# A change to a kernel

A Trainium2 kernel in raw Bass. Each change is traced through the code before it is run; then its result is given, and at the end why.

## The inputs

From the reference program:

~~~python
D_MODEL = 2048
BATCH = 1
SEQ = 256
DEPTH = 2
GRID_W = 64
CTX_LEN = 256
HEAD_DIM = 128
A_Q_HEADS = 8
A_KV_HEADS = 2
B_Q_HEADS = 8
B_KV_HEADS = 2
WINDOW = 128
ATTN_BLOCK = 128
ROPE_THETA = 10000.0
AXIS_DIM = HEAD_DIM // 2
Q_WIDTH = (A_Q_HEADS + B_Q_HEADS) * HEAD_DIM
KV_WIDTH = (A_KV_HEADS + B_KV_HEADS) * HEAD_DIM
ATTN_IN_WIDTH = Q_WIDTH + 2 * KV_WIDTH
HYENA_ORDER = 2
HYENA_IN_WIDTH = (HYENA_ORDER + 1) * D_MODEL
SHORT_CONV = 3
FILTER_EMB = 33
FILTER_HIDDEN = 64
DECAY_TARGET = 1e-2
FAST_DECAY_PCT = 0.3
SLOW_DECAY_PCT = 1.5
MAX_DECAY = math.log(DECAY_TARGET) / FAST_DECAY_PCT
MIN_DECAY = math.log(DECAY_TARGET) / SLOW_DECAY_PCT
D_FF = 4 * D_MODEL
N_MOD = 6
N_ATTN_LAYERS = (DEPTH + 1) // 2
N_HYENA_LAYERS = DEPTH // 2
EPS = 1e-6
kernel_name = 'hybrid_swa_axial_hyena_dit_block'
_drawn_inputs = setup_inputs
def setup_inputs(seed: int = 0) -> dict:
    key = jax.random.key(seed)
    ks = iter(jax.random.split(key, 40))
    def nrm(shape, scale):
        return scale * jax.random.normal(next(ks), shape, jnp.float32)
    D = D_MODEL
    NA = N_ATTN_LAYERS
    NH = N_HYENA_LAYERS
    return {
        'x': nrm((BATCH, SEQ, D), 1.0),
        'c': nrm((BATCH, D), 1.0),
        'ctx': nrm((BATCH, CTX_LEN, D), 1.0),
        'c_ctx': nrm((D,), 1.0),
        'mod_w': nrm((DEPTH, D, N_MOD * D), 0.5 * D ** -0.5),
        'mod_b': nrm((DEPTH, N_MOD * D), 0.01),
        'norm_mix_g': 1.0 + nrm((DEPTH, D), 0.02),
        'norm_mlp_g': 1.0 + nrm((DEPTH, D), 0.02),
        'attn_w_in': nrm((NA, D, ATTN_IN_WIDTH), D ** -0.5),
        'attn_w_out': nrm((NA, Q_WIDTH, D), Q_WIDTH ** -0.5),
        'attn_sink': nrm((NA, A_Q_HEADS), 1.0),
        'attn_q_norm': 1.0 + nrm((NA, HEAD_DIM), 0.02),
        'attn_k_norm': 1.0 + nrm((NA, HEAD_DIM), 0.02),
        'hy_w_in': nrm((NH, D, HYENA_IN_WIDTH), D ** -0.5),
        'hy_b_in': nrm((NH, HYENA_IN_WIDTH), 0.01),
        'hy_conv_w': nrm((NH, SHORT_CONV, HYENA_IN_WIDTH), SHORT_CONV ** -0.5),
        'hy_conv_b': nrm((NH, HYENA_IN_WIDTH), 0.01),
        'hy_f_w1': nrm((NH, FILTER_EMB, FILTER_HIDDEN), FILTER_EMB ** -0.5),
        'hy_f_b1': nrm((NH, FILTER_HIDDEN), 0.1),
        'hy_f_freq1': 1.0 + nrm((NH, FILTER_HIDDEN), 0.02),
        'hy_f_w2': nrm((NH, FILTER_HIDDEN, FILTER_HIDDEN), FILTER_HIDDEN ** -0.5),
        'hy_f_b2': nrm((NH, FILTER_HIDDEN), 0.1),
        'hy_f_freq2': 1.0 + nrm((NH, FILTER_HIDDEN), 0.02),
        'hy_f_w3': nrm((NH, FILTER_HIDDEN, HYENA_ORDER * D), FILTER_HIDDEN ** -0.5),
        'hy_skip': nrm((NH, HYENA_ORDER, D), 0.5),
        'hy_w_out': nrm((NH, D, D), D ** -0.5),
        'hy_b_out': nrm((NH, D), 0.01),
        'mlp_w1': nrm((DEPTH, D, D_FF), D ** -0.5),
        'mlp_w2': nrm((DEPTH, D_FF, D), D_FF ** -0.5),
        'final_g': 1.0 + nrm((D,), 0.02),
    }
def setup_inputs(seed=0):
    import zlib
    import numpy as np
    out = dict(_drawn_inputs(seed))
    spreads = {}
    factors = {'norm_mix_g': 2.884,
     'norm_mlp_g': 4.523,
     'attn_sink': 64.0,
     'attn_q_norm': 8.0,
     'attn_k_norm': 8.0,
     'hy_b_in': 12.164,
     'hy_conv_b': 12.977,
     'hy_f_freq1': 4.704,
     'hy_f_freq2': 5.087,
     'hy_b_out': 200.0,
     'final_g': 24.79}
    for name, (base, spread) in spreads.items():
        noise = np.random.default_rng([zlib.crc32(name.encode()), seed]).standard_normal(out[name].shape)
        drawn = base * np.exp(spread * noise) if base else spread * noise
        out[name] = jnp.asarray(drawn.astype(out[name].dtype))
    for name, factor in factors.items():
        out[name] = (out[name] * factor).astype(out[name].dtype)
    return out
~~~

## The kernel

This version passes the check below. Parts that the changes do not touch are left out, as marked.

~~~python
import math
from contextlib import ExitStack
import numpy as np
import concourse.bass as bass
from concourse import mybir
P = 128
D = 2048
TOK = 256
KB = D // P
D_FF = 4 * D
GRID_W = 64
HEAD = 128
THETA = 10000.0
WINDOW = 128
EPS = 1e-6
QSCALE = HEAD ** -0.5
HEADS = 16
A_HEADS = 8
KV_HEADS = 4
# ... lines 20 to 27 left out
UNIT_KB = 4
UNIT_COLS = 256
SLAB = 1024
RING = 4
PE_SLABS = (1, 4, 7, 10, 12, 14)
# ... lines 33 to 39 left out
ds = bass.ds
VECS = {}
# ... lines 42 to 53 stand in the diff
    swap = np.zeros((P, P), f32)
    for m in range(P):
        swap[m ^ 32, m] = 1.0
    tok = np.arange(TOK)
    inv = THETA ** (-np.arange(0, HEAD // 2, 2, dtype=f32) / f32(HEAD // 2))
    ang = np.empty((P, TOK), f32)
    for m in range(P):
        pos = (tok // GRID_W if m < HEAD // 2 else tok % GRID_W).astype(f32)
        ang[m] = pos * f32(inv[m % 32])
    sign = np.where((np.arange(P) // 32) % 2 == 0, -1.0, 1.0)[:, None]
# ... lines 64 to 71 stand in the diff
    fwd = np.concatenate([np.cos(th), -np.sin(th)], 1).reshape(2, P, 2 * NFREQ).transpose(1, 0, 2)
    n = np.arange(TOK)[None] + TOK // 2
    ph = np.pi * (np.arange(NFREQ)[:, None] + 0.5) * n / TOK
# ... lines 75 to 85 left out
def build(nc, a):
    stack = ExitStack()
    def sem(name):
        return stack.enter_context(nc.semaphore(name))
    def sb(name, shape, dt=F32, scope=None):
        return (scope or stack).enter_context(nc.sbuf_tensor(name, shape, dt))
    with stack:
# ... lines 93 to 97 left out
        silu = sb("silu", [P, 2 * KB])
        silu_e = sb("silu_e", [P, 2 * KB])
        gain = sb("gain", [P, 2 * KB])
# ... lines 101 to 111 stand in the diff
        w_lo = sb("w_lo", [P, RING, UNIT_KB, UNIT_COLS], F32R)
        slab = sb("slab", [P, RING, SLAB])
        acc = sb("acc", [P, 2, SLAB])
        lo_sum = sb("lo_sum", [P, 2, 2, TOK])
        sum_sb = sb("sum_sb", [P, 2, 2, TOK])
        with ExitStack() as early:
# ... lines 118 to 127 left out
            acc_odd = sb("acc_odd", [P, 2, SLAB], scope=s)
            rows = sb("rows", [2, SLAB], scope=s)
            sum_sq = sb("sum_sq", [P, 4, 2 * TOK], scope=s)
# ... lines 131 to 143 stand in the diff
            hm = sb("hm", [P, 2, 4, TOK], scope=s)
            sq = sb("sq", [P, 2, 4, TOK], scope=s)
            rn = [sb(n, [P, 2 * TOK], scope=s) for n in ("rn_a", "rn_r", "rn_y")]
            rn.append(rn[1])
            xc = sb("xc", [P, KB, TOK], scope=s)
# ... lines 149 to 159 stand in the diff
            h_spec = sb("h_spec", [P, 4, 512], scope=s)
            y_spec = sb("y_spec", [P, 2, 4, 256], scope=s)
            fwd = sb("fwd", [P, 2, 2 * NFREQ], scope=s)
            back = sb("back", [P, 4, TOK], scope=s)
        ps = stack.enter_context(nc.psum_tensor("ps", [P, 8, 512], F32))
        spec_dram = nc.dram_tensor("spec_dram", (8, P, 4, 512), F32, kind="Internal").ap()
# ... lines 166 to 172 stand in the diff
        in_fw, in_w1, in_feats, in_fwd0 = sem("in_fw"), sem("in_w1"), sem("in_feats"), sem("in_fwd0")
        in_rope = sem("in_rope")
# ... lines 175 to 178 left out
        slab_landed = [sem(f"slab_landed{j}") for j in range(RING)]
# ... lines 180 to 182 left out
        slabs_used, acc_ready = sem("slabs_used"), sem("acc_ready")
# ... lines 184 to 190 left out
        tables = sem("tables")
# ... lines 192 to 201 left out
        k_swapped, k_v, k_squared, kq_sums, k_spread = (sem(n) for n in (
            "k_swapped", "k_v", "k_squared", "kq_sums", "k_spread"))
# ... lines 204 to 210 stand in the diff
            "turned", "tok_ready", "z_spec", "spec_v", "y_back"))
        conv_v = [sem("conv_v0"), sem("conv_v1")]
# ... lines 213 to 218 left out
        M_Q = 0
        M_KV, M_ATT = M_Q + 8, M_Q + 12
# ... lines 221 to 225 left out
        FIN_Q, FIN_KV, FIN_ATT, FIN_OUT, FIN_MLP0 = 1, 2, 3, 4, 5
# ... lines 227 to 229 left out
        class Slabs:
            def __init__(self, layer, halves, per, m4, first_kb=0):
                self.layer, self.halves, self.per, self.m4, self.kb0 = layer, halves, per, m4, first_kb
            def each(self, i, j0, n):
                nh = len(self.halves)
                for j in range(j0, j0 + n):
                    kb = self.kb0 + i * (self.per // nh) + j // nh
                    first = isinstance(kb, int) and kb == 0
                    yield j % RING, self.m4 + i * (self.per // RING) + j // RING, kb, j % nh, self.halves[j % nh], first
        def sp_slabs(e, sl, i, j0, n):
            for slot, m4, kb, _, h, _ in sl.each(i, j0, n):
                e.wait_ge(slabs_used, 4 * m4 + slot + 1)
                e.dma_start(slab[:, slot, :], a["mod_w"][sl.layer, ds(kb * P, P), ds(h * SLAB, SLAB)]
                            ).then_inc(slab_landed[slot], 16)
# ... lines 244 to 294 left out
        def dve_slabs(e, sl, i, j0, n):
            for slot, m4, kb, ac, _, first in sl.each(i, j0, n):
                e.wait_ge(slab_landed[slot], 16 * (m4 + 1))
                scale = silu[:, ds(kb, 1)]
                if first:
                    e.tensor_scalar(acc[:, ac], slab[:, slot], scale, None, ALU.mult).then_inc(slabs_used, 1)
                else:
                    e.wait_ge(slabs_used, 4 * m4 + slot + 5 - len(sl.halves))
                    e.scalar_tensor_tensor(acc[:, ac], slab[:, slot], scale, acc[:, ac],
                                           ALU.mult, ALU.add).then_inc(slabs_used, 1)
        def dve_finish(e, fin, dests):
            e.wait_ge(mod_cols, fin + 1)
            for h in range(len(dests)):
                ins = e.tensor_reduce(mod_part[:, h], ps[:, 4 + 2 * h:6 + 2 * h, :].rearrange("p a (b k) -> p (a b) k", k=P),
                                      AX.X, ALU.add)
            ins.then_inc(mod_summed, 1)
            e.wait_ge(mod_summed, fin + 1)
            for h, at in enumerate(dests):
                ins = e.tensor_tensor(mod[:, ds(at, half)], mod_part[:, h], vec("mod_b", at, half), ALU.add)
            ins.then_inc(mod_ready, 1)
            e.wait_ge(mod_ready, fin + 2)
# ... lines 316 to 498 left out
        def dve_rsqrt(e, r, sums, n, scale, eps, out, *waits, temps=(rs_a, rs_r, rs_y, rs_t)):
            for w in waits:
                e.wait_ge(*w)
            A, R, Y, Tm = (t[:, 0:n] for t in temps)
            e.tensor_scalar(A, sums, scale, eps, ALU.mult, ALU.add).then_inc(rs_v, 1)
            e.wait_ge(rs_v, 6 * r + 1)
            e.reciprocal(R, A).then_inc(rs_v, 1)
            e.wait_ge(rs_root, r + 1)
            e.tensor_tensor(Tm, Y, Y, ALU.mult).then_inc(rs_v, 1)
            e.wait_ge(rs_v, 6 * r + 3)
            e.tensor_tensor(Tm, Tm, A, ALU.mult).then_inc(rs_v, 1)
            e.wait_ge(rs_v, 6 * r + 4)
            e.tensor_scalar(Tm, Tm, -0.5, 1.5, ALU.mult, ALU.add).then_inc(rs_v, 1)
            e.wait_ge(rs_v, 6 * r + 5)
            e.tensor_tensor(out, Y, Tm, ALU.mult).then_inc(rs_v, 1)
            e.wait_ge(rs_v, 6 * r + 6)
# ... lines 515 to 522 left out
        def dve_normalise(e, k, src, gains_ap, shift_ap, c):
# ... lines 524 to 531 left out
            for kk in range(4):
                kb = ds(4 * c + kk, 1)
                if shift_ap is None:
                    ins = e.tensor_scalar(h[:, kk], h[:, kk], gains_ap[:, kb], None, ALU.mult)
                else:
                    ins = e.tensor_scalar(h[:, kk], h[:, kk], gains_ap[:, kb], shift_ap[:, kb],
                                          ALU.mult, ALU.add)
            ins.then_inc(normed, 1)
        def dve_norm_lo(e, k, dst, c):
            e.wait_ge(norm_hi, 4 * k + c + 1)
            e.tensor_tensor(dst[:, ds(4 * c, 4), TOK:2 * TOK], norm_part(k, c),
                            dst[:, ds(4 * c, 4), 0:TOK].bitcast(F32), ALU.subtract).then_inc(norm_ready, 1)
        def act_norm_hi(e, k, dst, c):
            e.wait_ge(normed, 8 * k + 2 * c + 2)
            e.activation(dst[:, ds(4 * c, 4), 0:TOK], norm_part(k, c), ACT.Copy).then_inc(norm_hi, 1)
        def dve_gain(e, n, dst, scale_cols, g):
            e.scalar_tensor_tensor(dst, scale_cols, 1.0, g, ALU.add, ALU.mult).then_inc(gains, 1)
            e.wait_ge(gains, n)
        def mods(layer, s_):
            return mod[:, (layer * N_MOD + s_) * KB:(layer * N_MOD + s_ + 1) * KB]
        NORM_X = (0, x, gain[:, 0:KB], mods(0, 0), lat)
# ... lines 553 to 561 stand in the diff
            return Slabs(1, [2 * q_ - 1 + down], 4, M_MLP0 + 8 * q_ + 4 * down)
        def sl_hy(c):
            return Slabs(1, [7 + c], 4, M_HY + 4 * c)
        SL_HOUT = Slabs(1, [11], 4, M_HOUT)
        HB = SLAB // P
        def mod_col(layer, half_):
            return layer * N_MOD * KB + half_ * HB
# ... lines 569 to 573 left out
        def _(e):
# ... lines 575 to 577 left out
            e.dma_start(const[:], a["const"]).then_inc(in_const, 16)
            e.dma_start(fwd0[:], a["fwd"]).then_inc(in_fwd0, 16)
            e.wait_ge(started, 1)
            with e.Fori(0, 2) as cc:
                for par in range(2):
                    c = 2 * cc + par
                    for j in range(16):
# ... lines 585 to 593 left out
                        if j in (4, 7):
                            name, dst, signal = (("x", x, in_x), ("ctx", xc, in_ctx))[j // 7]
                            e.dma_start(dst[:, ds(4 * c, 4), :], a[name][:, ds(4 * c, 4), :]).then_inc(signal, 16)
            for j in range(START_RING):
                e.wait_ge(start_free[j], 4 * 2 + 1)
            sp_call(e, T_Q, 4, a["attn_w_in"], 0, 0, SL_Q)
# ... lines 600 to 607 stand in the diff
                sp_call(e, T + 4, 4, a[f"mlp_w2_{layer}"], q_ * D, 0, sl_down)
            mlp(0, T_MLP0, 0, SL_UP0, sl_mlp0(0, 1))
            with e.Fori(1, w_ff) as q_:
# ... lines 611 to 629 left out
        @block.tensor
# ... lines 631 to 637 stand in the diff
            e.wait_ge(in_feats, 16)
# ... lines 639 to 644 left out
            e.wait_ge(in_const, 16)
            def pe_slab(c, r):
                j = PE_SLABS[r]
                e.wait_ge(start_landed[j % START_RING], 16 * (2 * c + j // START_RING + 1))
                pair = silu[:].rearrange("p (w k) -> p w k", w=2)[:, :, j]
                for b in range(2):
                    mm = e.matmul(ps[0:2, 4 + b, :], pair, start_slot(j)[:, b * 512:(b + 1) * 512],
                                  start=(r == 0), stop=(r == len(PE_SLABS) - 1))
                mm.then_inc(start_free[j % START_RING], 1)
            with e.Fori(0, 2) as cc:
                for par in range(2):
# ... lines 656 to 690 left out
                    for b in range(half):
                        mm = e.transpose(ps[:, 0, 2 * b:2 * b + 2], rows[:, b * P:(b + 1) * P], ident[0:2, 0:2])
                    mm.then_inc(start_turned, 1)
            e.wait_ge(sq_summed, 10)
            for c in range(4):
                mm = e.matmul(ps[:, 1, :], ones[:], sum_sq[:, c, :], start=(c == 0), stop=(c == 3))
            mm.then_inc(square_sums, 8)
# ... lines 698 to 706 left out
            e.wait_ge(mod_ready, FIN_KV + 2)
            for h in range(KV_HEADS):
                for tb in range(4):
# ... lines 710 to 718 stand in the diff
                for c in range(4):
                    e.wait_ge(k_squared, h + 1)
                    tb = (h * 4 + c) % 8
                    mm = e.matmul(ps[:, 6, tb:tb + 1], k_sq[:, 2 * h + c // 2, (c % 2) * P:(c % 2 + 1) * P],
                                  ones[:, 0:1], start=True, stop=True)
            mm.then_inc(kq_sums, 1)
            for hp in range(4):
                e.wait_ge(k_squared, 3 + hp)
                if hp == 0:
                    e.wait_ge(rs_v, 6 * 2 + 1)
                for h in range(2):
                    for tb in range(2):
                        col = (2 * hp + h) * 2 + tb
                        mm = e.matmul(ps[:, 6, 16 + col:17 + col], k_sq[:, 2 * (hp % 2) + h, tb * P:(tb + 1) * P],
                                      ones[:, 0:1], start=True, stop=True)
                mm.then_inc(kq_sums, 1)
            e.wait_ge(rs_v, 6 * 2 + 6)
            e.wait_ge(v_ready, 4)
            for h in range(2):
                for c in range(4):
                    mm = e.matmul(ps[:, h, c * P:(c + 1) * P], rs_k[:, 4 * h + c:4 * h + c + 1].to_broadcast([P, P]),
# ... lines 740 to 780 stand in the diff
                pe_iter(e, T_OUT + i, alt, lambda j: (head_ready, 2 + HEADS))
# ... lines 782 to 798 left out
            with e.Fori(0, 4) as c:
                for k in range(3):
                    pe_iter(e, T_HY + 3 * c + k, lat, lambda j: (norm_ready, 13 + j))
                def turn(o, hf):
                    if o == 0:
                        e.wait_ge(tapped, 4 * (3 * c + 3))
                    else:
                        e.wait_ge(conv_v[hf], 6 * c + 3)
                    for tb in range(2):
                        for fb in range(2):
                            mm = e.transpose(ps[:, hf, tb * 256 + fb * P:tb * 256 + (fb + 1) * P],
                                             u[:, 0, 2 * hf + fb, tb * P:(tb + 1) * P], ident)
                    mm.then_inc(turned, 1)
# ... lines 812 to 850 left out
        def _(e):
# ... lines 852 to 859 stand in the diff
            e.activation(hid_1[:], hid_a[:], ACT.Sin).then_inc(hid_sin, 1)
            e.wait_ge(hid_v, 14)
            e.activation(hid_2[:], hid_a[:], ACT.Sin).then_inc(hid_sin, 1)
            with e.Fori(0, 4) as c:
                for o in range(2):
                    e.wait_ge(spec_stored, 16 * (2 * c + o + 1))
                    for f in range(4):
                        e.wait_ge(spec_mm, 4 * (2 * c + o) + f + 1)
                        e.activation(spec[:, f], ps[:, 2 + f % 2, :], ACT.Copy).then_inc(spec_copied, 1)
                        if f == 0:
                            for b in range(4):
                                turned_taps = ps[:, 6 + b // 2, (b % 2) * TOK:(b % 2 + 1) * TOK]
                                e.activation(turned_taps, turned_taps, ACT.Square,
                                             accum_out=tap_sums[:, ds(o * KB + 4 * c + b, 1)])
# ... lines 874 to 876 left out
                    if o == 0:
                        e.wait_ge(sq_summed, 2 * c + 2)
                        for k, (src, landed) in enumerate(((x, in_x), (xc, in_ctx))):
                            e.wait_ge(landed, 16 * (c + 1))
                            e.activation(sq[:, k], src[:, ds(4 * c, 4), :], ACT.Square).then_inc(squares, 1)
                e.activation(rows[:].rearrange("w (b n) -> w b n", b=2), ps[0:2, 4:6, :], ACT.Copy).then_inc(rows_copied, 1)
# ... lines 883 to 889 left out
            for h in range(2):
                e.wait_ge(psum_free, 2 * (T_KV + 2))
                e.activation(k_sq[:, 2 * h:2 * h + 2, :].rearrange("p a t -> p (a t)"), kt[:, 2 + h, :],
                             ACT.Square).then_inc(k_squared, 1)
            for hp in range(4):
                e.wait_ge(kq_sums, 1 if hp < 2 else hp)
                e.activation(k_sq[:, 2 * (hp % 2):2 * (hp % 2) + 2, :], q[:, A_HEADS + 2 * hp:A_HEADS + 2 * hp + 2, :],
                             ACT.Square).then_inc(k_squared, 1)
            for h in range(KV_HEADS):
                e.wait_ge(vt_turned, h + 1)
# ... lines 900 to 940 stand in the diff
                norm = NORM_MLP[layer] if prev is None else None
# ... lines 942 to 961 left out
            with e.Fori(0, 4) as c:
# ... lines 963 to 972 left out
                for hf in range(2):
                    e.wait_ge(conv_v[hf], 6 * c + 6)
                    e.activation(alt[:, ds(4 * c + 2 * hf, 2), 0:TOK], u[:, 0, 2 * hf:2 * hf + 2], ACT.Copy).then_inc(z_hi, 1)
# ... lines 976 to 984 left out
        def _(e):
            e.sem_inc(split_ready, 8)
            e.sem_inc(psum_free, 2)
            e.sem_inc(slabs_used, 4)
            for j in range(START_RING):
                e.sem_inc(start_free[j], 1)
            e.sem_inc(mod_ready, 1)
            e.sem_inc(taps_ready, 4)
# ... lines 993 to 1002 stand in the diff
            e.tensor_scalar(silu_e[:], silu_e[:], 1.0, None, ALU.add).then_inc(silu_v, 1)
            e.wait_ge(silu_v, 1)
            e.reciprocal(silu[:], silu_e[:]).then_inc(silu_v, 1)
            e.wait_ge(silu_v, 2)
            e.tensor_tensor(silu[:], silu[:], vec("c", 0, 2 * KB), ALU.mult).then_inc(silu_v, 1)
            def hidden_arg(n, b, fr):
                e.wait_ge(hid_mm, n + 1)
                e.tensor_scalar(hid_a[:], ps[0:HID, n, 0:TOK], b, fr, ALU.add, ALU.mult).then_inc(hid_v, 1)
                e.wait_ge(hid_v, 7 * n + 1)
                e.tensor_scalar(hid_k[:], hid_a[:], 1.0 / (2.0 * math.pi), MAGIC, ALU.mult, ALU.add).then_inc(hid_v, 1)
                e.wait_ge(hid_v, 7 * n + 2)
                e.tensor_scalar(hid_k[:], hid_k[:], MAGIC, None, ALU.subtract).then_inc(hid_v, 1)
                parts = [6.28125, 0.0019340515136718750]
                parts.append(2.0 * math.pi - sum(parts))
                for m, part in enumerate(parts):
                    e.wait_ge(hid_v, 7 * n + 3 + m)
                    e.scalar_tensor_tensor(hid_a[:], hid_k[:], -part, hid_a[:], ALU.mult, ALU.add).then_inc(hid_v, 1)
# ... lines 1020 to 1025 left out
            with e.Fori(0, 2) as cc:
                for par in range(2):
# ... lines 1028 to 1055 left out
                    for w in range(2):
                        ins = e.tensor_reduce(mod_part[:, w], ps[:, 4 + 2 * w:6 + 2 * w, :].rearrange(
                            "p a (b k) -> p (a b) k", k=P), AX.X, ALU.add)
                    ins.then_inc(silu_v, 1)
                    e.wait_ge(silu_v, 4 + c)
                    e.tensor_tensor(start_part[:, :, ds(half * c, half)], mod_part[:],
                                    ps[:, 0, 0:2 * half].rearrange("p (b w) -> p w b", w=2), ALU.add).then_inc(start_summed, 1)
            e.wait_ge(start_summed, 5)
            for w, dst in enumerate((mod, mod_ctx)):
                ins = e.tensor_tensor(dst[:, 0:2 * KB], start_part[:, w], vec("mod_b", 0, 2 * KB), ALU.add)
            ins.then_inc(mod_ready, 1)
            e.sem_inc(mod_summed, 1)
# ... lines 1068 to 1071 left out
            dve_gain(e, 2, gain[:, KB:2 * KB], mod_ctx[:, KB:2 * KB], vec("mix_g", 0, KB))
            r = dve_call(e, T_Q, 4, None, Queries, SL_Q, None, NORM_X)
            dve_finish(e, FIN_Q, [mod_col(0, 4), mod_col(0, 5)])
            dve_iter(e, T_KV, r, KeysValues(kt), 0, SL_KV)
# ... lines 1076 to 1091 stand in the diff
                e.tensor_tensor(dst, dst, q_sin[:], ALU.add).then_inc(done, 1)
# ... lines 1093 to 1179 stand in the diff
            dve_finish(e, FIN_OUT, [mod_col(0, 7), mod_col(0, 10)])
            dve_rsqrt(e, 4, ps[:, 6, 0:TOK], TOK, 1.0 / D, EPS, rs_tok[:, 0:TOK], (square_sums, 12), temps=rn)
# ... lines 1182 to 1197 left out
            e.tensor_tensor(gate_bias[:], mods(1, 2), vec("b_out", 0, KB), ALU.mult)
# ... lines 1199 to 1281 left out
def kernel(**inputs):
# ... lines 1283 to 1288 left out
    arrays["ctx"] = feature_major(i["ctx"][0])
    arrays["vecs"] = np.ascontiguousarray(np.concatenate([
# ... lines 1291 to 1297 stand in the diff
        f_w1, i["hy_f_w2"][0], i["hy_f_b1"].T, i["hy_f_freq1"].T, i["hy_f_b2"].T, i["hy_f_freq2"].T], 1))
    arrays["w3"] = i["hy_f_w3"][0].reshape(HID, 2, D)
# ... lines 1300 to 1312 left out
~~~

## The check

Each version is built for the chip and then run in the instruction-level simulator with its race detector on. The run must end, and the outputs must be finite and agree with the reference within bounds. A version can fail by a data race, a semaphore race, a deadlock, NaN or inf, wrong values, a read of memory that it has not written, or a refusal by the build. The simulator fills memory that was never written with NaN and refuses most reads of bytes that still belong to an earlier tile.

## Change 1, to the kernel above

~~~diff
--- before.py
+++ after.py
@@ -42,12 +42,13 @@
 _at = 0
 for _name, _n in (("c", KB), ("c_ctx", KB), ("mod_b", 2 * N_MOD * KB), ("mix_g", 2 * KB), ("mlp_g", 2 * KB),
                   ("final_g", KB), ("b_in", 3 * KB), ("conv_w", 9 * KB), ("conv_b", 3 * KB), ("skip", 2 * KB),
-                  ("b_out", KB), ("q_norm", 1), ("k_norm", 1), ("sink", A_HEADS)):
+                  ("b_out", KB), ("q_norm", 1), ("k_norm", 1), ("sink", HEADS)):
     VECS[_name] = _at
     _at += _n
 N_VECS = _at
 IDENT, SWAP, N_CONST = 0, P, 2 * P
-COS, SIN, MASK, N_ROPE = 0, TOK, 2 * TOK, 3 * TOK
+COS, SIN, MASK, N_ROPE = 0, TOK, 2 * TOK, 2 * TOK + KV_HEADS * 2 * P
+NO_SINK = -1e30
 def constants():
     f32 = np.float32
     ident = np.eye(P, dtype=f32)
@@ -64,8 +65,9 @@
     q = np.arange(P)[:, None]
     k = np.arange(P)[None]
     mask = np.stack([np.where(k + P - q <= WINDOW, 0.0, -1e30), np.where(q + P - k <= WINDOW, 0.0, -1e30)], 1)
+    mask = np.concatenate([mask, mask, 0.0 * mask, 0.0 * mask], 1)
     const = np.concatenate([ident, swap], 1)
-    rope = np.concatenate([np.cos(ang), np.sin(ang) * sign, mask.reshape(P, 2 * P)], 1)
+    rope = np.concatenate([np.cos(ang), np.sin(ang) * sign, mask.reshape(P, KV_HEADS * 2 * P)], 1)
     t = np.arange(TOK)[:, None]
     f = np.arange(NFREQ)[None] + 0.5
     th = np.pi * f * t / TOK
@@ -101,11 +103,12 @@
         gate_bias = sb("gate_bias", [P, KB])
         ones = sb("ones", [P, P])
         mod_part = sb("mod_part", [P, 2, SLAB // P])
-        neg_sink = sb("neg_sink", [P, A_HEADS])
+        neg_sink = sb("neg_sink", [P, HEADS])
+        sm = sb("sm", [P, 2, 4])
         rs_a, rs_r = sb("rs_a", [P, 32]), sb("rs_r", [P, 32])
         rs_y, rs_t = sb("rs_y", [P, 32]), sb("rs_t", [P, 32])
         tap_sums = sb("tap_sums", [P, 2 * KB])
-        rs_k, rs_q = sb("rs_k", [P, 8]), sb("rs_q", [P, 16])
+        rs_k, rs_q = sb("rs_k", [P, 8]), sb("rs_q", [P, 2 * HEADS])
         rs_filter = sb("rs_filter", [P, 32])
         raw = sb("raw", [P, RING, UNIT_KB, UNIT_COLS])
         w_hi = sb("w_hi", [P, RING, UNIT_KB, UNIT_COLS], F32R)
@@ -131,13 +134,13 @@
             fwd0 = sb("fwd0", [P, 2, 2 * NFREQ], scope=s)
         with ExitStack() as mid:
             s = mid
-            probs = sb("probs", [P, 2, 512], scope=s)
+            probs = sb("probs", [P, 4, 512], scope=s)
             probs_t = sb("probs_t", [P, 2, 4, TOK], scope=s)
-            q_rot = sb("q_rot", [P, 2, TOK], scope=s)
+            k_sq = probs_t[:, 0]
+            q_rot = sb("q_rot", [P, 2, 2, TOK], scope=s)
             q_sin = sb("q_sin", [P, 2, TOK], scope=s)
-            k_sq = sb("k_sq", [P, 4, TOK], scope=s)
-            sm = sb("sm", [P, 2, 4], scope=s)
             v = sb("v", [P, KV_HEADS, 4, HEAD], scope=s)
+            v_now = sb("v_now", [P, 4, HEAD], scope=s)
         lat = sb("lat", [P, KB, 2 * TOK], F32R)
         alt = sb("alt", [P, KB, 2 * TOK], F32R)
         with ExitStack() as s:
@@ -149,11 +152,9 @@
             rs_tok = sb("rs_tok", [P, 2 * TOK], scope=s)
         with ExitStack() as s:
             rope = sb("rope", [P, N_ROPE], scope=s)
-            swap_q, swap_k = sb("swap_q", [P, P], scope=s), sb("swap_k", [P, P], scope=s)
             q = sb("q", [P, HEADS, TOK], scope=s)
             kt = sb("kt", [P, KV_HEADS, 2 * TOK], scope=s)
             vt = sb("vt", [P, KV_HEADS, 2 * TOK], scope=s)
-            cos_q, cos_k = sb("cos_q", [P, TOK], scope=s), sb("cos_k", [P, TOK], scope=s)
         with ExitStack() as s:
             u = sb("u", [P, 3, 4, TOK], scope=s)
             z_tok = sb("z_tok", [P, 2, 2, 256], scope=s)
@@ -166,7 +167,7 @@
         ident = const[:, IDENT:IDENT + P]
         swap = const[:, SWAP:SWAP + P]
         cos, sin = rope[:, COS:COS + TOK], rope[:, SIN:SIN + TOK]
-        mask = rope[:, MASK:MASK + 2 * P].rearrange("p (b k) -> p b k", b=2)
+        mask = rope[:, MASK:N_ROPE].rearrange("p (h b k) -> p h b k", h=KV_HEADS, b=2)
         def vec(name, i=0, n=1):
             return vecs[:, ds(VECS[name] + i, n)]
         in_const, in_vecs, in_x, in_ctx = sem("in_const"), sem("in_vecs"), sem("in_x"), sem("in_ctx")
@@ -204,7 +205,8 @@
         q_swapped, q_v = sem("q_swapped"), sem("q_v")
         scores, scored_v, row_max, exp_done, prob_v, probs_turned, probs_copied = (sem(n) for n in (
             "scores", "scored_v", "row_max", "exp_done", "prob_v", "probs_turned", "probs_copied"))
-        scored_w = sem("scored_w")
+        scored_w, recip_v, v_copied = sem("scored_w"), sem("recip_v"), sem("v_copied")
+        b_scaled = sem("b_scaled")
         head_out, head_hi, head_ready = sem("head_out"), sem("head_hi"), sem("head_ready")
         h_landed = sem("h_landed")
         turned, tok_ready, z_spec, spec_v, y_back = (sem(n) for n in (
@@ -553,9 +555,19 @@
         NORM_CTX = (1, xc, gain[:, KB:2 * KB], mod_ctx[:, 0:KB], alt)
         NORM_MLP = ((2, x, gain[:, 0:KB], mods(0, 3), lat), (4, x, gain[:, 0:KB], mods(1, 3), lat))
         NORM_HY = (3, x, gain[:, 0:KB], mods(1, 0), lat)
+        def after(n, k):
+            return not isinstance(n, int) or n >= k
+        def all_steps(e, step):
+            for i in range(8):
+                step(0, i)
+            with e.Fori(1, KV_HEADS - 1) as kv:
+                for i in range(8):
+                    step(kv, i)
+            for i in range(11):
+                step(KV_HEADS - 1, i, True)
         SL_Q = Slabs(0, [4, 5], 8, M_Q)
         SL_KV = Slabs(0, [6], 8, M_KV)
-        SL_ATT = [Slabs(0, [8, 9], 4, M_ATT + n, 2 * n) for n in range(8)]
+        SL_ATT = Slabs(0, [8, 9], 8, M_ATT)
         SL_OUT = Slabs(0, [7, 10], 8, M_OUT)
         SL_UP0 = Slabs(0, [11], 4, M_MLP0)
         def sl_mlp0(q_, down):
@@ -600,8 +612,8 @@
             e.wait_ge(norm_ready, 8)
             e.dma_start(rope[:], a["rope"]).then_inc(in_rope, 16)
             sp_call(e, T_KV, 2, a["attn_w_in"], 0, KV_COL, SL_KV)
-            for n in range(8):
-                sp_slabs(e, SL_ATT[n], 0, 0, 4)
+            with e.Fori(0, KV_HEADS) as kv:
+                sp_slabs(e, SL_ATT, kv, 0, 8)
             sp_call(e, T_OUT, 4, a["attn_w_out"], 0, 0, SL_OUT)
             def mlp(layer, T, q_, sl_up, sl_down):
                 sp_call(e, T, 4, a[f"mlp_w1_{layer}"], 0, q_ * D, sl_up)
@@ -631,7 +643,6 @@
         def _(e):
             e.sem_inc(units_done, 8)
             e.sem_inc(taps_mm, 4)
-            e.sem_inc(scores, 1)
             e.sem_inc(mod_cols, 1)
             e.wait_ge(started, 1)
             e.wait_ge(in_fw, 16)
@@ -710,9 +721,9 @@
                     mm = e.transpose(ps[:, h, tb * P:(tb + 1) * P], vt[:, h, tb * P:(tb + 1) * P], ident)
                 mm.then_inc(vt_turned, 1)
             for pr in range(2):
-                e.wait_ge(tables, 5)
+                e.wait_ge(b_scaled, 1 + pr)
                 for h in range(2):
-                    mm = e.matmul(ps[:, 4 + pr, h * TOK:(h + 1) * TOK], swap_k[:] if pr else swap,
+                    mm = e.matmul(ps[:, 4 + pr, h * TOK:(h + 1) * TOK], swap,
                                   kt[:, 2 * pr + h, 0:TOK], start=True, stop=True)
                 mm.then_inc(k_swapped, 1)
             for h in range(2):
@@ -740,41 +751,44 @@
                                   ident, start=True, stop=True)
             mm.then_inc(k_spread, 1)
             e.wait_ge(k_v, 6)
-            def pe_heads(kv, n, pair):
-                e.wait_ge(q_v, 3 * n + 3)
-                e.matmul(ps[:, 0, :], swap if kv < 2 else swap_q[:], q[:, ds(4 * kv + 2 * pair, 2), :],
-                         start=True, stop=True).then_inc(q_swapped, 1)
-                e.wait_ge(q_v, 3 * n + 6)
-                def score(j):
-                    e.wait_ge(exp_done, 4 * n + j + 1)
-                    e.matmul(ps[:, 1 + j % 2, :], q_rot[:, j // 2, (j % 2) * P:(j % 2 + 1) * P], kt[:, kv, :],
-                             start=True, stop=True).then_inc(scores, 1)
-                def turn(j):
-                    e.wait_ge(prob_v, 4 * n + j + 1)
-                    e.wait_ge(probs_copied, 4 * n + j + 1)
+            def swap_pair(pair):
+                if not isinstance(pair, int) or pair:
+                    e.wait_ge(q_v, 3 * pair)
+                e.matmul(ps[:, 0, :], swap, q[:, ds(2 * pair, 2), :], start=True, stop=True).then_inc(q_swapped, 1)
+            def pe_step(kv, i, last=False):
+                n = 8 * kv + i
+                if i < 8:
+                    if i % 4 == 0:
+                        e.wait_ge(q_v, 3 * (2 * kv + i // 4) + 3)
+                    if after(n, 2):
+                        e.wait_ge(exp_done, n - 1)
+                    e.matmul(ps[:, 1 + i % 2, :], q_rot[:, i // 4, i // 2 % 2, (i % 2) * P:(i % 2 + 1) * P],
+                             kt[:, ds(kv, 1), :], start=True, stop=True).then_inc(scores, 1)
+                    if i == 1:
+                        swap_pair(2 * kv + 1)
+                    if i == 5 and not last:
+                        swap_pair(2 * kv + 2)
+                if after(n, 2) and i < 10:
+                    e.wait_ge(prob_v, n - 1)
+                    if after(n, 4):
+                        e.wait_ge(probs_copied, n - 3)
                     for kc in range(4):
-                        mm = e.transpose(ps[:, 3 + j % 2, kc * P:(kc + 1) * P], probs[:, j % 2, kc * P:(kc + 1) * P], ident)
+                        mm = e.transpose(ps[:, 3 + i % 2, kc * P:(kc + 1) * P],
+                                         probs[:, (i - 2) % 4, kc * P:(kc + 1) * P], ident)
                     mm.then_inc(probs_turned, 1)
-                def values(h):
-                    e.wait_ge(probs_copied, 4 * n + 2 * h + 2 + 2)
-                    e.wait_ge(head_ready, 2 * n + h + 1)
+                if after(n, 4) and i % 2 == 0:
+                    head = 4 * kv + i // 2 - 2
+                    if i == 4:
+                        e.wait_ge(v_copied, kv + 1)
+                    e.wait_ge(probs_copied, n - 2)
+                    e.wait_ge(head_ready, head + 1)
+                    at = (i // 2) % 2
                     for kc in range(4):
-                        mm = e.matmul(ps[:, 5 + h, 0:TOK], v[:, kv, kc, :], probs_t[:, h, kc, :],
+                        mm = e.matmul(ps[:, 5 + at, 0:TOK], v_now[:, kc, :], probs_t[:, at, kc, :],
                                       start=(kc == 0), stop=(kc == 3))
                     mm.then_inc(head_out, 1)
-                score(0)
-                score(1)
-                turn(0)
-                score(2)
-                turn(1)
-                score(3)
-                values(0)
-                turn(2)
-                turn(3)
-                values(1)
-            for kv in range(KV_HEADS):
-                with e.Fori(0, 2) as pair:
-                    pe_heads(kv, 2 * kv + pair, pair)
+            swap_pair(0)
+            all_steps(e, pe_step)
             e.wait_ge(head_ready, 2 + HEADS)
             pe_finish(e, M_OUT, FIN_ATT, 2)
             with e.Fori(0, 4) as i:
@@ -852,8 +866,6 @@
             e.sem_inc(hi_ready, 8)
             e.sem_inc(lo_copied, 2)
             e.sem_inc(spec_copied, 2)
-            e.sem_inc(exp_done, 2)
-            e.sem_inc(probs_copied, 2)
             e.wait_ge(in_vecs, 16)
             e.activation(silu_e[:], vec("c", 0, 2 * KB), ACT.Exp, scale=-1.0).then_inc(silu_exp, 1)
             e.wait_ge(hid_v, 7)
@@ -900,41 +912,37 @@
                 e.activation(v[:, h].rearrange("p a d -> p (a d)"), ps[:, h, :], ACT.Copy).then_inc(v_ready, 1)
             act_root(e, 2, 8)
             act_root(e, 3, 16)
-            def act_heads(kv, n, pair):
-                def soft(j):
-                    h = 4 * kv + 2 * pair + j // 2
-                    e.wait_ge(row_max, 4 * n + j + 1)
-                    e.wait_ge(probs_turned, 4 * n + j + 1)
-                    m = sm[:, j % 2]
-                    scale = 1.0 if kv < 2 else rs_q[:, ds(2 * (h - A_HEADS) + j % 2, 1)]
-                    ins = e.activation(probs[:, j % 2, :], ps[:, 1 + j % 2, :], ACT.Exp, bias=m[:, 0:1], scale=scale,
-                                       accum_out=m[:, 1:2])
-                    if kv < 2:
-                        ins = e.activation(m[:, 2:3], vec("sink", h), ACT.Exp, bias=m[:, 0:1])
-                    ins.then_inc(exp_done, 1)
-                def copy(j):
-                    e.wait_ge(probs_turned, 4 * n + j + 1 + 2)
-                    if j % 2 == 0:
-                        e.wait_ge(head_out, 2 * n + j // 2 + 1)
-                    e.activation(probs_t[:, j // 2, :, (j % 2) * P:(j % 2 + 1) * P],
-                                 ps[:, 3 + j % 2, :].rearrange("p (k t) -> p k t", k=4), ACT.Copy).then_inc(probs_copied, 1)
-                def head(h):
-                    e.wait_ge(head_out, 2 * n + h + 1 + 2)
-                    e.activation(alt[:, ds(4 * kv + 2 * pair + h, 1), 0:TOK], ps[:, 5 + h:6 + h, 0:TOK],
-                                 ACT.Copy).then_inc(head_hi, 1)
-                soft(0)
-                soft(1)
-                copy(0)
-                soft(2)
-                copy(1)
-                soft(3)
-                head(0)
-                copy(2)
-                copy(3)
-                head(1)
-            for kv in range(KV_HEADS):
-                with e.Fori(0, 2) as pair:
-                    act_heads(kv, 2 * kv + pair, pair)
+            def act_step(kv, i, last=False):
+                n = 8 * kv + i
+                if i < 8:
+                    e.wait_ge(row_max, n + 1)
+                    if after(n, 4):
+                        e.wait_ge(probs_turned, n - 3)
+                    m = sm[:, i % 2]
+                    e.activation(probs[:, i % 4, :], ps[:, 1 + i % 2, :], ACT.Exp, bias=m[:, 0:1],
+                                 scale=rs_q[:, ds(n, 1)], accum_out=m[:, 1:2])
+                    e.activation(m[:, 2:3], vec("sink", 4 * kv + i // 2), ACT.Exp, bias=m[:, 0:1]).then_inc(exp_done, 1)
+                if after(n, 1) and i < 9:
+                    e.wait_ge(recip_v, n)
+                    p_ = probs[:, (i - 1) % 4, :]
+                    e.activation(p_, p_, ACT.Identity, scale=sm[:, (i - 1) % 2, 3:4]).then_inc(prob_v, 1)
+                if after(n, 2) and i < 10:
+                    e.wait_ge(probs_turned, n - 1)
+                    head = 4 * kv + i // 2 - 1
+                    if i % 2 == 0 and after(head, 2):
+                        e.wait_ge(head_out, head - 1)
+                    e.activation(probs_t[:, (i // 2 - 1) % 2, :, (i % 2) * P:(i % 2 + 1) * P],
+                                 ps[:, 3 + i % 2, :].rearrange("p (k t) -> p k t", k=4), ACT.Copy).then_inc(probs_copied, 1)
+                if i == 3:
+                    if after(kv, 1):
+                        e.wait_ge(head_out, 4 * kv)
+                    e.activation(v_now[:], v[:, ds(kv, 1)].rearrange("p a k d -> p (a k) d"), ACT.Copy).then_inc(v_copied, 1)
+                if (after(n, 5) and i % 2 == 1 and i < 8) or i in (9, 10):
+                    head = 4 * kv + (i - 5) // 2 + (i == 10)
+                    e.wait_ge(head_out, head + 1)
+                    at = (i // 2) % 2 if i < 10 else 1
+                    e.activation(alt[:, ds(head, 1), 0:TOK], ps[:, 5 + at:6 + at, 0:TOK], ACT.Copy).then_inc(head_hi, 1)
+            all_steps(e, act_step)
             def mlp(layer, q_, prev):
                 T = (T_MLP0, T_MLP1)[layer] + 8 * q_
                 h0, n_out = 32 * layer + 8 * q_, (OUT_M0, OUT_M1)[layer] + 8 * q_
@@ -993,10 +1001,7 @@
             e.sem_inc(sq_summed, 2)
             e.sem_inc(start_summed, 1)
             e.sem_inc(spec_stored, 16)
-            e.sem_inc(q_v, 3)
-            e.sem_inc(probs_turned, 2)
             e.sem_inc(head_ready, 2)
-            e.sem_inc(head_out, 2)
             e.sem_inc(spec_v, 6)
             e.memset(ones[:], 1.0).then_inc(started, 1)
             e.wait_ge(silu_exp, 1)
@@ -1076,16 +1081,16 @@
             dve_iter(e, T_KV + 1, KeysValues(kt), KeysValues(vt), 1, SL_KV)
             dve_flush(e, T_KV + 1, KeysValues(vt))
             e.wait_ge(in_rope, 16)
-            e.wait_ge(in_const, 16)
             qn, kn = vec("q_norm"), vec("k_norm")
-            e.tensor_scalar(cos_q[:], cos, qn, None, ALU.mult).then_inc(tables, 1)
-            e.tensor_scalar(cos_k[:], cos, kn, None, ALU.mult).then_inc(tables, 1)
-            e.tensor_scalar(swap_q[:], swap, qn, None, ALU.mult).then_inc(tables, 1)
-            e.tensor_scalar(swap_k[:], swap, kn, None, ALU.mult).then_inc(tables, 1)
-            e.tensor_scalar(neg_sink[:], vec("sink", 0, A_HEADS), -1.0, None, ALU.mult).then_inc(tables, 1)
+            e.tensor_scalar(neg_sink[:], vec("sink", 0, HEADS), -1.0, None, ALU.mult)
+            e.memset(rs_q[:, 0:2 * A_HEADS], 1.0).then_inc(b_scaled, 1)
+            e.wait_ge(k_squared, 2)
+            e.tensor_scalar(kt[:, 2:4, :], kt[:, 2:4, :], kn, None, ALU.mult).then_inc(b_scaled, 1)
+            e.wait_ge(k_squared, 6)
+            e.tensor_scalar(q[:, A_HEADS:HEADS, :], q[:, A_HEADS:HEADS, :], qn, None, ALU.mult).then_inc(b_scaled, 1)
             sin_b = sin.rearrange("p (a t) -> p a t", a=1).to_broadcast([P, 2, TOK])
-            def rotate(dst, src, bank, table, done, n):
-                tb_ = table.rearrange("p (a t) -> p a t", a=1).to_broadcast([P, 2, TOK])
+            def rotate(dst, src, bank, done, n):
+                tb_ = cos.rearrange("p (a t) -> p a t", a=1).to_broadcast([P, 2, TOK])
                 e.tensor_tensor(q_sin[:], ps[:, bank, :].rearrange("p (a t) -> p a t", a=2), sin_b, ALU.mult)
                 e.tensor_tensor(dst, src, tb_, ALU.mult).then_inc(done, 1)
                 e.wait_ge(done, n + 1)
@@ -1093,87 +1098,63 @@
                 e.wait_ge(done, n + 2)
             dve_finish(e, FIN_KV, [mod_col(0, 6)])
             e.wait_ge(k_swapped, 1)
-            rotate(kt[:, 0:2, 0:TOK], kt[:, 0:2, 0:TOK], 4, cos, k_v, 0)
+            rotate(kt[:, 0:2, 0:TOK], kt[:, 0:2, 0:TOK], 4, k_v, 0)
             dve_rsqrt(e, 2, ps[:, 6, 0:8], 8, 1.0 / HEAD, EPS, rs_k[:], (kq_sums, 1))
             e.wait_ge(k_swapped, 2)
-            rotate(kt[:, 2:4, 0:TOK], kt[:, 2:4, 0:TOK], 5, cos_k[:], k_v, 2)
-            dve_rsqrt(e, 3, ps[:, 6, 16:32], 16, 1.0 / HEAD, EPS * QSCALE * QSCALE, rs_q[:], (kq_sums, 5))
+            rotate(kt[:, 2:4, 0:TOK], kt[:, 2:4, 0:TOK], 5, k_v, 2)
+            dve_rsqrt(e, 3, ps[:, 6, 16:32], 16, 1.0 / HEAD, EPS * QSCALE * QSCALE, rs_q[:, 2 * A_HEADS:], (kq_sums, 5))
             e.wait_ge(rs_v, 6 * 3 + 6)
-            e.tensor_scalar(rs_q[:], rs_q[:], QSCALE, None, ALU.mult).then_inc(k_v, 1)
+            e.tensor_scalar(rs_q[:, 2 * A_HEADS:], rs_q[:, 2 * A_HEADS:], QSCALE, None, ALU.mult).then_inc(k_v, 1)
             e.wait_ge(k_spread, 1)
             for h in range(2):
                 kl, kc = kt[:, 2 + h, 0:TOK], kt[:, 2 + h, TOK:2 * TOK]
                 e.tensor_tensor(kl, kl, ps[:, h, 0:TOK], ALU.mult)
-                ins = e.scalar_tensor_tensor(kc, kc, kn, ps[:, h, TOK:2 * TOK], ALU.mult, ALU.mult)
+                ins = e.tensor_tensor(kc, kc, ps[:, h, TOK:2 * TOK], ALU.mult)
             ins.then_inc(k_v, 1)
             e.wait_ge(k_v, 6)
-            e.memset(acc[:], 0.0).then_inc(acc_ready, 1)
-            e.wait_ge(acc_ready, 4 * (16 - len(PE_SLABS)) + 1)
-            def dve_heads(kv, n, pair):
-                e.wait_ge(q_swapped, n + 1)
-                e.wait_ge(scores, 4 * n + 1)
-                hq = q[:, ds(4 * kv + 2 * pair, 2), :]
-                tb_ = (cos if kv < 2 else cos_q[:]).rearrange("p (a t) -> p a t", a=1).to_broadcast([P, 2, TOK])
+            def rotate_pair(pair, at):
+                e.wait_ge(q_swapped, pair + 1)
+                hq = q[:, ds(2 * pair, 2), :]
+                cos_b = cos.rearrange("p (a t) -> p a t", a=1).to_broadcast([P, 2, TOK])
                 e.tensor_tensor(q_sin[:], ps[:, 0, :].rearrange("p (a t) -> p a t", a=2), sin_b, ALU.mult).then_inc(q_v, 1)
-                e.tensor_tensor(q_rot[:], hq, tb_, ALU.mult).then_inc(q_v, 1)
-                e.wait_ge(q_v, 3 * n + 5)
-                e.tensor_tensor(q_rot[:], q_rot[:], q_sin[:], ALU.add).then_inc(q_v, 1)
-                def peak(j):
-                    h = 4 * kv + 2 * pair + j // 2
-                    e.wait_ge(scores, 4 * n + j + 2)
-                    m, s_ = sm[:, j % 2], ps[:, 1 + j % 2, :]
-                    if kv < 2:
-                        part = s_[:, (1 - j % 2) * P:(2 - j % 2) * P]
-                        e.tensor_tensor(part, part, mask[:, j % 2, :], ALU.add).then_inc(scored_v, 1)
-                        e.wait_ge(scored_v, 2 * (4 * n + j) + 1)
-                    else:
-                        e.sem_inc(scored_v, 1)
+                e.tensor_tensor(q_rot[:, at], hq, cos_b, ALU.mult).then_inc(q_v, 1)
+                e.wait_ge(q_v, 3 * pair + 2)
+                e.tensor_tensor(q_rot[:, at], q_rot[:, at], q_sin[:], ALU.add).then_inc(q_v, 1)
+                e.wait_ge(q_v, 3 * pair + 3)
+            def dve_step(kv, i, last=False):
+                n = 8 * kv + i
+                if i < 8:
+                    m, s_ = sm[:, i % 2], ps[:, 1 + i % 2, :]
+                    e.wait_ge(scores, n + 1)
+                    if after(n, 2):
+                        e.wait_ge(prob_v, n - 1)
+                    part = s_[:, (1 - i % 2) * P:(2 - i % 2) * P]
+                    e.tensor_tensor(part, part, mask[:, ds(kv, 1), i % 2, :], ALU.add).then_inc(scored_v, 1)
+                    e.wait_ge(scored_v, 2 * n + 1)
                     e.tensor_reduce(m[:, 3:4], s_, AX.X, ALU.max, negate=True).then_inc(scored_v, 1)
-                    e.wait_ge(scored_v, 2 * (4 * n + j) + 2)
-                    if kv < 2:
-                        e.tensor_tensor(m[:, 0:1], m[:, 3:4], neg_sink[:, ds(h, 1)], ALU.min).then_inc(row_max, 1)
-                    else:
-                        e.tensor_tensor(m[:, 0:1], m[:, 3:4], rs_q[:, ds(2 * (h - A_HEADS) + j % 2, 1)],
-                                        ALU.mult).then_inc(row_max, 1)
-                def weigh(j):
-                    m = sm[:, j % 2]
-                    e.wait_ge(exp_done, 4 * n + j + 1 + 2)
-                    if kv < 2:
-                        e.tensor_tensor(m[:, 1:2], m[:, 1:2], m[:, 2:3], ALU.add).then_inc(scored_w, 1)
-                        e.wait_ge(scored_w, 2 * (4 * n + j) + 1)
-                    else:
-                        e.sem_inc(scored_w, 1)
-                    e.reciprocal(m[:, 3:4], m[:, 1:2]).then_inc(scored_w, 1)
-                    e.wait_ge(scored_w, 2 * (4 * n + j) + 2)
-                    e.tensor_scalar(probs[:, j % 2, :], probs[:, j % 2, :], m[:, 3:4], None, ALU.mult).then_inc(prob_v, 1)
-                def head(h):
-                    e.wait_ge(head_hi, 2 * n + h + 1)
-                    at = ds(4 * kv + 2 * pair + h, 1)
-                    e.tensor_tensor(alt[:, at, TOK:2 * TOK], ps[:, 5 + h:6 + h, 0:TOK], alt[:, at, 0:TOK].bitcast(F32),
-                                    ALU.subtract).then_inc(head_ready, 1)
-                def fold(j):
-                    for slot, m4, kb, ac, _, _ in Slabs(0, [8, 9], 4, M_ATT + n, 2 * n).each(0, j, 1):
-                        e.wait_ge(slab_landed[slot], 16 * (m4 + 1))
-                        e.wait_ge(slabs_used, 4 * m4 + slot + 3)
-                        e.scalar_tensor_tensor(acc[:, ac], slab[:, slot], silu[:, ds(kb, 1)], acc[:, ac],
-                                               ALU.mult, ALU.add).then_inc(slabs_used, 1)
-                peak(0)
-                peak(1)
-                weigh(0)
-                fold(0)
-                peak(2)
-                weigh(1)
-                fold(1)
-                peak(3)
-                weigh(2)
-                fold(2)
-                head(0)
-                weigh(3)
-                fold(3)
-                head(1)
-            for kv in range(KV_HEADS):
-                with e.Fori(0, 2) as pair:
-                    dve_heads(kv, 2 * kv + pair, pair)
+                    e.wait_ge(scored_v, 2 * n + 2)
+                    e.scalar_tensor_tensor(m[:, 0:1], m[:, 3:4], rs_q[:, ds(n, 1)], neg_sink[:, ds(4 * kv + i // 2, 1)],
+                                           ALU.mult, ALU.min).then_inc(row_max, 1)
+                if after(n, 1) and i < 9:
+                    m = sm[:, (i - 1) % 2]
+                    e.wait_ge(exp_done, n)
+                    e.tensor_tensor(m[:, 1:2], m[:, 1:2], m[:, 2:3], ALU.add).then_inc(scored_w, 1)
+                    e.wait_ge(scored_w, n)
+                    e.reciprocal(m[:, 3:4], m[:, 1:2]).then_inc(recip_v, 1)
+                if i == 2:
+                    rotate_pair(2 * kv + 1, 1)
+                if i == 6 and not last:
+                    rotate_pair(2 * kv + 2, 0)
+                if i < 8:
+                    dve_slabs(e, SL_ATT, kv, i, 1)
+                if (after(n, 5) and i % 2 == 1 and i < 8) or i in (9, 10):
+                    head = 4 * kv + (i - 5) // 2 + (i == 10)
+                    e.wait_ge(head_hi, head + 1)
+                    at = (i // 2) % 2 if i < 10 else 1
+                    e.tensor_tensor(alt[:, ds(head, 1), TOK:2 * TOK], ps[:, 5 + at:6 + at, 0:TOK],
+                                    alt[:, ds(head, 1), 0:TOK].bitcast(F32), ALU.subtract).then_inc(head_ready, 1)
+            rotate_pair(0, 0)
+            all_steps(e, dve_step)
             r = dve_call(e, T_OUT, 4, None, lambda i: Gated(G1, i, OUT_0), SL_OUT,
                          (FIN_ATT, [mod_col(0, 8), mod_col(0, 9)]))
             dve_flush(e, T_OUT + 3, r)
@@ -1291,7 +1272,7 @@
         columns(i["c"]), columns(i["c_ctx"]), columns(i["mod_b"]), columns(i["norm_mix_g"]), columns(i["norm_mlp_g"]),
         columns(i["final_g"]), columns(i["hy_b_in"]), columns(i["hy_conv_w"]), columns(i["hy_conv_b"]),
         columns(i["hy_skip"]), columns(i["hy_b_out"]), columns(i["attn_q_norm"]), columns(i["attn_k_norm"]),
-        np.broadcast_to(i["attn_sink"], (P, A_HEADS))], 1))
+        np.broadcast_to(i["attn_sink"], (P, A_HEADS)), np.full((P, HEADS - A_HEADS), NO_SINK, np.float32)], 1))
     f_w1 = np.zeros((HID, HID), np.float32)
     f_w1[:FILTER_EMB] = i["hy_f_w1"][0]
     arrays["f_w"] = np.ascontiguousarray(np.concatenate([
~~~

### Trace

1. Hunks in order.
 - `sink` widens to HEADS columns. `N_ROPE` grows to 2*256+4*256 = 1536 columns. The mask becomes 8 blocks, the last four zero.
 - `neg_sink` becomes [P,16] and `rs_q` [P,32]. `sm` moves to the outer stack.
 - mid scope: `probs` 4 slots, `k_sq = probs_t[:, 0]`, `q_rot` [P,2,2,TOK], new `v_now`. `swap_q`, `swap_k`, `cos_q`, `cos_k` go.
 - Semaphores `recip_v`, `v_copied`, `b_scaled` are new. Helpers `after` and `all_steps` are new, and `SL_ATT` is one object with per=8.
 - SP loops `SL_ATT` over kv. PE drops `sem_inc(scores, 1)`; the K swap waits on `b_scaled`; the heads become `pe_step`.
 - ACT drops its presets of `exp_done` and `probs_copied`. DVE drops those of `q_v`, `probs_turned`, `head_out`. Both become step functions.
 - DVE scales `kt` and `q` by the norms in place. The `acc` memset goes. The host pads the sink with -1e30.

2. Mask and sink. `mask` is [P,2,P]; concatenating four on axis 1 gives [P,8,P], reshaped to (P,1024). `KV_HEADS * 2 * P` = 1024, so the shapes agree. Groups 0 and 1 are masked, 2 and 3 zero. The host sink columns are 8 + 8 = 16. For B heads `neg_sink` = 1e30; min(-max*rs, 1e30) is -max*rs, and Exp(-1e30 + bias) is 0. The multiplier for A heads is 1.0 by the memset of `rs_q[:, 0:16]`. This closes.

3. `k_sq` is now `probs_t[:, 0]`, [P,4,TOK], the same shape as before. Its last reader is the PE norm matmul with `kq_sums` 5. The first write of `probs_t` is ACT's `probs_copied`, after `probs_turned`, itself PE-issued after those matmuls. Closes.

4. In-place scaling by norms. `b_scaled` 1 comes with the memset; PE's pr=0 waits for 1. DVE then waits for `k_squared` 2 before scaling `kt[:, 2:4]`: ACT's two squares of `kt[:, 2+h]` are the readers, each adding 1, so both have read. What of the next wait, `k_squared` 6, before scaling q? ACT's hp=2 square waits for `kq_sums` 2, hp=3 for 3. `kq_sums` 1 comes from the PE block that needs `k_squared` up to 4 (h=0..3 under `k_squared, h + 1`).

5. That block needs its opening line, which lies in the left-out lines; the visible loop is `for c in range(4)` with `h * 4 + c` over h. `tb` modulo 8 and `2 * h + c // 2` on a four-slot `k_sq` imply two h's. So `kq_sums` 1 needs `k_squared` 2. Then for hp, `wait_ge(k_squared, 3 + hp)`, and at hp == 0: `e.wait_ge(rs_v, 6 * 2 + 1)`. So PE's hp=0 matmuls wait for DVE to have begun `dve_rsqrt(e, 2, ...)`, which adds the 13th count on `rs_v`.

6. Where does DVE reach `dve_rsqrt(e, 2)`? After `e.wait_ge(k_squared, 6)`, the q scaling, `dve_finish(FIN_KV)` and rotate. So what must precede `k_squared` 6? ACT hp=0 and hp=1 wait only for `kq_sums` 1, giving `k_squared` 3 and 4. ACT hp=2 waits for `kq_sums` 2, from PE hp=0. PE hp=0 waits for `k_squared` 3, then `rs_v` 13. `rs_v` 13 is issued by DVE in `dve_rsqrt(e, 2)`, behind its wait for `k_squared` 6. ACT hp=2 would give 5 and hp=3 gives 6. This is a cycle: DVE waits for 6, ACT stands at 4 waiting for `kq_sums` 2, PE waits for `rs_v` 13, DVE has not issued it.

7. Could `rs_v` already be at 13? `dve_rsqrt` adds 6 per call: the tensor_scalar, reciprocal, two multiplies, the tensor_scalar and the last multiply. Its own wait after the first instruction is `6 * r + 1`, so r=2's first instruction makes it 13 if calls 0 and 1 came earlier. Calls run in r order, and r=3 and r=4 are visible later, so two calls give 12. A preset of `rs_v` is not among the printed ones, and it would break the equality that call r's wait expects.

8. Could `k_squared` reach 6 otherwise? The printed increments are two in `for h in range(2)` and four in `for hp in range(4)`: 6 in all, the last of them at `kq_sums` 3. PE's own `wait_ge(k_squared, 3 + hp)` with hp up to 3 needs 6, which agrees with no preset. A preset of `kq_sums` is also excluded, since `dve_rsqrt(e, 2, ..., (kq_sums, 1))` takes 1 as the first real block and `(kq_sums, 5)` as the total 1 + 4.

9. Does PE stand behind anything else that could let `rs_v` pass? PE's K swap for pr=0 and pr=1 precedes the kq block and waits for `b_scaled` 1 and 2. DVE gives 2 after `k_squared` 2, which ACT gives after `psum_free` alone. So PE reaches hp == 0 and stops there. In the old code DVE had no wait on `k_squared` before `dve_rsqrt(e, 2)`; it went from tables through `dve_finish` and rotate, so 13 came freely. The new line adds the missing edge.

10. One further order: the squares at `k_sq[:, 2 * h + c // 2]` for hp=2 must not overwrite slots until `kq_sums` 2, so ACT cannot run ahead. The cycle has no slack.

11. The remaining places, briefly. `dve_slabs` on `SL_ATT`: per 8 and nh 2 give kb = 4*i + j//2, covering 0..15 over kv 0..3, m4 = M_ATT + 2*kv + j//4, equal to the old M_ATT + n. `first` fires only at kv == 0, j 0 and 1, where the int 0 gives kb 0; the memset is thus replaced. The step loops: score n=0 writes bank 1 with no wait; n=2 waits for `exp_done` 1. `prob_v` now comes from ACT, one per row, 32 in all. At i=8 of the last kv, n=32, turn waits for `prob_v` 31. These close.

12. `v_now` at kv=1: ACT waits for `head_out` 4 at i=3; PE issues the output of head 3 at kv=1, i=2, before i=4's wait for `v_copied` 2. Closes. `rs_q[:, ds(n,1)]` for B is 16 + 2*(h-8) + j, equal to n. Closes.

13. Weighing: the step machinery and the slab counts hold, but the setup has a three-engine wait ring on `k_squared` 6, `kq_sums` 2 and `rs_v` 13, met on every schedule before any head runs. The forecast is a stop with the engines waiting on one another. What is left unprinted is the head of the kq block and the early rsqrt calls, and the printed counts constrain both.

Verdict before the run: it deadlocks (chance of passing: 4 in 100).

### Result

The version deadlocked.

~~~text
DeadlockException: Deadlock detected!
simulate(): machine quiescent with 55 timeline(s) still parked — deadlock:
  core 0 I-13032: parked on SemWait { wait: SyncWait { sync_type: semaphore, id: 96, ant_name: Some("barrier_Pool_Activation_PE_DVE_SP_gather"), wait_mode: sem_ge_imm, wait_value: Some(4), wait_reg: None }, receive_overhead_ns: 8 }
  core 0 I-13118: parked on SemWait { wait: SyncWait { sync_type: semaphore, id: 128, ant_name: Some("slabs_used"), wait_mode: sem_ge_reg, wait_value: None, wait_reg: Some("SP_tmp_756") }, receive_overhead_ns: 0 }
  core 0 I-3255: parked on SemWait { wait: SyncWait { sync_type: semaphore, id: 151, ant_name: Some("mod_ready"), wait_mode: sem_ge_imm, wait_value: Some(4), wait_reg: None }, receive_overhead_ns: 29 }
~~~

## Trying a fix

Step 6 found it: DVE's `e.wait_ge(k_squared, 6)` stands too early. `mod_ready` 4 is PE's `FIN_KV + 2`, posted by the `dve_finish` behind that wait; SP's `slabs_used` stop likely follows. The cut list names no `rs_v`. Scaling q after `dve_rsqrt(e, 2, ...)` breaks both rings.

~~~diff
--- before.py
+++ after.py
@@ -1087,6 +1087,4 @@
             e.wait_ge(k_squared, 2)
             e.tensor_scalar(kt[:, 2:4, :], kt[:, 2:4, :], kn, None, ALU.mult).then_inc(b_scaled, 1)
-            e.wait_ge(k_squared, 6)
-            e.tensor_scalar(q[:, A_HEADS:HEADS, :], q[:, A_HEADS:HEADS, :], qn, None, ALU.mult).then_inc(b_scaled, 1)
             sin_b = sin.rearrange("p (a t) -> p a t", a=1).to_broadcast([P, 2, TOK])
             def rotate(dst, src, bank, done, n):
@@ -1103,4 +1101,6 @@
             e.wait_ge(k_swapped, 2)
             rotate(kt[:, 2:4, 0:TOK], kt[:, 2:4, 0:TOK], 5, k_v, 2)
+            e.wait_ge(k_squared, 6)
+            e.tensor_scalar(q[:, A_HEADS:HEADS, :], q[:, A_HEADS:HEADS, :], qn, None, ALU.mult).then_inc(b_scaled, 1)
             dve_rsqrt(e, 3, ps[:, 6, 16:32], 16, 1.0 / HEAD, EPS * QSCALE * QSCALE, rs_q[:, 2 * A_HEADS:], (kq_sums, 5))
             e.wait_ge(rs_v, 6 * 3 + 6)
~~~

`mod_ready` 4 and `rs_v` 13 now come before the wait, so PE and ACT can bring `k_squared` to 6. The scaling still follows ACT's last square of q and precedes `rotate_pair(0, 0)`, hence every swap of a B pair. The head loops' counts close on recount. The remaining risk is a fault hidden until now: `rope` grew and moved `q` over other early buffers, whose users are partly unprinted. Chance of passing: 82 in 100.

The patched version passed the check.

The pass confirms that moving the wait and the q scaling cures the deadlock; it does not test either ring alone, and the patched version was not run on a chip. No order is added: `dve_rsqrt(e, 3, ...)` waits for `kq_sums` 5, which already needs `k_squared` 6. Nothing of the change is given up. The feared overlap of `q` with early buffers raised no fault. No other printed place needs mending.

## Why change 1 failed

A wait can end only if no increment that it needs stands behind it. ACT's third square needs `kq_sums` 1, which PE issues past its `FIN_KV` wait. Hoisting `dve_finish` alone would leave the `rs_v` ring (not run). Before change 1, DVE had no printed `k_squared` wait ahead of `dve_finish(e, FIN_KV, ...)` or `dve_rsqrt(e, 2, ...)`. The rule comes from the code. A chip would hang too (not run): the Trainium skill's page on hangs names unsatisfiable semaphore waits.

The trace in hindsight. The forecast of a deadlock was right, but the ring named was not the one met. Step 6 found the faulty DVE wait, and listed `dve_finish(FIN_KV)` behind it without following its increment.

Step 6: "ACT stands at 4", "PE waits for `rs_v` 13": ACT has given 2 at most and PE stands at `mod_ready` 4. Step 9: "PE reaches hp == 0 and stops there": false, for the same reason. Step 13: `kq_sums` 2 and `rs_v` 13 should read `kq_sums` 1 and `mod_ready` 4. Step 4: "up to 4 (h=0..3)": 2, as step 5 corrects. Step 5: "lies in the left-out lines": the diff prints `for h in range(2):`, so step 13 is also wrong to call the head of the kq block unprinted. Step 10 quotes the first block's index; the hp sums read `k_sq[:, 2 * (hp % 2) + h, ...]`. Step 11: "with no wait": score n=0 has no `exp_done` wait, but it waits for `q_v` 3.

The `rs_v` ring is real but shadowed; the patched version has neither. Step 7 leaned on unprinted rsqrt calls.

To carry over. When a wait is added on one engine, list every increment that engine issues after it, and check whether the awaited producers need any of them, starting from the earliest wait on the other engines' queues.
